# A change to a kernel

A Trainium2 kernel in Tile. Each change is traced through the code before it is run; then its result is given, and at the end why.

## The inputs

From the reference program:

~~~python
D_MODEL = 1024
BATCH = 1
SEQ = 512
DEPTH = 2
N_MIXERS = 4
DN_ALPHA = (2.0 * DEPTH) ** 0.25
DN_BETA = (8.0 * DEPTH) ** -0.25
LN_EPS = 1e-5
GDN_HEADS = 8
GDN_DK = D_MODEL // GDN_HEADS
GDN_DV = D_MODEL // GDN_HEADS
GDN_CONV = 4
GDN_CHUNK = 64
RET_HEADS = 4
RET_DK = D_MODEL // RET_HEADS
RET_DV = 2 * D_MODEL // RET_HEADS
RET_CHUNK = 128
RET_ROPE_BASE = 10000.0
GMLP_CHUNK = 128
GMLP_WIDTH = 2 * D_MODEL
GMLP_GROUPS = 8
SB_HEADS = 16
SB_DH = D_MODEL // SB_HEADS
SB_BLOCK = 128
FFN_HIDDEN = ((8 * D_MODEL // 3 + 255) // 256) * 256
FFN_CONV = 3
F32 = jnp.float32
DEPTH_2 = 1
HG_HEADS = 4
HG_HD = 128
HG_WIDTH = HG_HEADS * HG_HD
HG_CHUNK = 64
NSA_HEADS = 8
NSA_KV_HEADS = 2
NSA_HD = 64
NSA_GROUP = NSA_HEADS // NSA_KV_HEADS
NSA_WIDTH = NSA_HEADS * NSA_HD
NSA_KV_WIDTH = NSA_KV_HEADS * NSA_HD
N_BRANCH = 3
CMP_BLOCK = 32
CMP_STRIDE = 16
CMP_HIDDEN = 256
SLC_BLOCK = 64
SLC_TOPK = 16
SLC_Q_CHUNK = 64
WIN = 512
WIN_Q_BLOCK = 128
ROPE_DIM = NSA_HD // 4
def setup_inputs(seed=0):
    out = dict(first_inputs(seed))
    for name, value in second_inputs(seed + 1).items():
        if name != "x":
            out[name + "_2"] = value
    return out
def setup_inputs(seed=0):
    import zlib
    import numpy as np
    out = dict(_drawn_inputs(seed))
    spreads = {}
    factors = {'cond_b': 8.0,
     'ada_b': 4.429,
     'ffn_conv_b': 8.0,
     'gdn_norm_w': 8.0,
     'norm1_g_2': 6.833,
     'hg_norm_g_2': 22.073,
     'q_norm_g_2': 93.804,
     'k_norm_g_2': 30.593,
     'pe_cmp_2': 200.0,
     'norm2_g_2': 20.198,
     'conv_b_2': 20.775}
    for name, (base, spread) in spreads.items():
        noise = np.random.default_rng([zlib.crc32(name.encode()), seed]).standard_normal(out[name].shape)
        drawn = base * np.exp(spread * noise) if base else spread * noise
        out[name] = __import__('jax').numpy.asarray(drawn.astype(out[name].dtype))
    for name, factor in factors.items():
        out[name] = (out[name] * factor).astype(out[name].dtype)
    return out
~~~

## The kernel

This version passes the check below. Parts that the changes do not touch are left out, as marked.

~~~python
import math
from contextlib import ExitStack
from functools import partial
from itertools import chain, product
import numpy as np
import concourse.bass as bass
import concourse.tile as tile
from concourse import mybir
from concourse._compat import with_exitstack
import concourse._compat as _compat
def _warn_once_fixed(msg, *args, **kwargs):
    kwargs.pop("level", None)
# ... lines 13 to 23 left out
OP = mybir.AluOpType
# ... lines 25 to 27 left out
T = 512
D = 1024
FF = 2816
# ... lines 31 to 105 left out
def kernel_body(ctx: ExitStack, tc: tile.TileContext, a, out: bass.AP):
# ... lines 107 to 109 left out
    class Engine:
        def __init__(self, eng):
            self.eng, self.last, self.tail = eng, None, None
        def __getattr__(self, name):
            f = getattr(self.eng, name)
            def call(*args, **kw):
                r = f(*args, **kw)
                if strict[0] == 2:
                    if self.tail is not None and self.eng is not nc.tensor:
                        nosync(r, self.tail)
                    self.tail = r
                elif strict[0] and self.last is not None:
# ... lines 122 to 125 left out
    V, A, G, PE = [Engine(e) for e in (nc.vector, nc.scalar, nc.gpsimd, nc.tensor)]
# ... lines 127 to 129 left out
    cpool = ctx.enter_context(tc.tile_pool(name="cpool", bufs=1))
    wpool = ctx.enter_context(tc.tile_pool(name="wpool", bufs=1))
    apool = ctx.enter_context(tc.tile_pool(name="apool", bufs=1))
    tpool = ctx.enter_context(tc.tile_pool(name="tpool", bufs=1))
    psum = ctx.enter_context(tc.tile_pool(name="psum", bufs=1, space=PSUM))
# ... lines 135 to 137 left out
    def act(o, i, func, **kw):
        name = SETS.get(func)
        if name is None:
            return A.activation(o, i, func, **kw)
        if table[0] != name:
            load = A.preload_act_table_set(name)
            for u in table[2]:
                nosync(load, u)
            table[:3] = [name, load, []]
        r = A.activation(o, i, func, **kw)
        nosync(r, table[1])
        table[2].append(r)
        return r
    UK = 2
    NA, NZ, NB, NT, NQ, NS = 48, 8, 3, 6, 10, 12
    def at(dt=F32, name="at"):
# ... lines 154 to 164 left out
    def mmp(name="mm"):
        return psum.tile([P, T], F32, name=name, tag="mm", bufs=4)
    def psp(name="ps"):
        return psum.tile([P, T], F32, name=name, tag="ps", bufs=4)
# ... lines 169 to 207 left out
    for half, src in ((0, vec), (1, vecb)):
        pv = psp("pv")
        for k in range(3):
            PE.transpose(pv[:, k * P:(k + 1) * P], src[:, k * P:(k + 1) * P], ident)
# ... lines 212 to 216 left out
    def wload(src, k0, nk, c0):
        raw = wpool.tile([P, UK, 256], F32, name="wr", tag="wr", bufs=4)[:, :nk]
        SP.dma_start(raw, rows(src[k0 * P:(k0 + nk) * P, c0:c0 + 256]))
        return raw
    def wunit(src, k0, nk, c0):
        raw = ahead.pop((k0, c0)) if (k0, c0) in ahead else wload(src, k0, nk, c0)
# ... lines 223 to 225 left out
        hi = wpool.tile([P, UK, 256], F32R, name="wh", tag="wh", bufs=3)[:, :nk, :n]
# ... lines 227 to 247 left out
        pace[1] = PE.matmul(ps, w[1], h[0], start=False, stop=last)
    def skew(jobs):
        for t in range(max(len(j) + u for u, j in enumerate(jobs))):
            for u in range(len(jobs)):
                if 0 <= t - u < len(jobs[u]):
                    jobs[u][t - u]()
            yield
    def dense_fm(*args, **kw):
        for _ in dense_gen(*args, **kw):
            pass
    later = []
    ALL, HALF = slice(0, T), [slice(0, T // 2), slice(T // 2, T)]
    def dense_gen(hs, src, groups, evac, feed=None, split_last=False, late_low=False, mid=None):
        if callable(hs):
            hs = hs()
        kt = len(hs) if feed is None else 8
        def products(k, cells, ts=ALL, own=False):
            h = [x[:, ts] for x in hs[k]]
            start, end = k == 0 and (own or ts.start == 0), k == kt - 1 and (own or ts.stop == T)
            if gn or not late_low:
                for c, (ps, hi, lo) in enumerate(cells):
                    mm3(ps[:, ts], (hi, lo), h, start, end)
                    if mid and not gn:
                        mid(k, c)
                return
            for ps, hi, lo in cells:
                PE.matmul(ps[:, ts], hi, h[0], start=start, stop=False)
                PE.matmul(ps[:, ts], lo, h[0], start=False, stop=False)
            for ps, hi, lo in cells:
                pace[1] = PE.matmul(ps[:, ts], hi, h[1], start=False, stop=end)
        for gn, grp in enumerate(groups):
# ... lines 279 to 285 stand in the diff
            for k0 in range(0, kt, UK):
                nk = min(UK, kt - k0)
                halves = late_low and gn == 0 and k0 == 0
                if len(hs) <= k0:
                    feed(*[k0, 0][:1 + halves])
                quiet[0] = apart or (late_low and gn == 0)
                units = [partial(wunit, src, k0, nk, g[0]) for g in grp]
                us = first_units(units) if halves else [u() for u in units]
                hold[:] = []
                if apart and k0 >= kt - 2 * UK:
                    held += [(k0 + k, us[0][0][:, k], us[0][1][:, k]) for k in range(nk)]
                    continue
                for u, ts in enumerate(HALF if halves or apart else [ALL]):
                    if u and halves:
                        feed(k0, 1)
                        hold[:] = [table[7], table[4]]
                    for k in range(nk):
                        products(k0 + k, [(pss[u if apart else gi][n], hi[:, k, n * P:n * P + P],
                                           lo[:, k, n * P:n * P + P])
                                          for gi, (hi, lo) in enumerate(us) for n in range(2)], ts, apart)
                for x in later:
                    x[0] -= 1
                while later and later[0][0] <= 0:
                    later.pop(0)[1]()
                yield
            if held:
                for u, ts in enumerate(HALF):
                    for n in range(2):
                        for k, hi, lo in held:
                            products(k, [(pss[u][n], hi[:, n * P:n * P + P], lo[:, n * P:n * P + P])], ts, True)
                        while later:
                            later.pop(0)[1]()
                        evac(grp[0][1] * 2 + n, pss[u][n], ts)
                yield
                continue
            for _ in skew([evac(g[1] * 2 + n, pss[gi][n]) or [] for gi, g in enumerate(grp) for n in range(2)]):
                pass
    def dense_tm(hs, src, cols, evac, feed=None):
        kt = len(hs) if feed is None else 8
        ps = [psp("mmt") if feed and i in (1, 2) else mmp("mmt") for i in range(4)]
        for k0 in range(0, kt, UK):
            halves = len(hs) == k0 == 0
            if len(hs) <= k0:
                feed(*[k0, 0][:1 + halves])
            quiet[0] = bool(feed)
            units = [partial(wunit, src, k0, UK, c0) for c0 in cols]
            us = first_units(units) if halves else [u() for u in units]
            hold[:] = []
            for tiles in [[0, 1], [2, 3]] if halves else [range(4)]:
                if halves and tiles[0]:
                    feed(k0, 1)
                    hold[:] = [table[7], table[4]]
                for k, (u, (hi, lo)), i in product(range(k0, k0 + UK), enumerate(us), tiles):
                    ts = slice(i * P, (i + 1) * P)
                    o = ps[i][:, u * 256:u * 256 + 256]
                    hh, hl = hs[k][0][:, ts], hs[k][1][:, ts]
                    PE.matmul(o, hh, hi[:, k - k0], start=k + u == 0, stop=False)
                    PE.matmul(o, hh, lo[:, k - k0], start=False, stop=False)
                    pace[1] = PE.matmul(o, hl, hi[:, k - k0], start=False, stop=k == kt - 1 and u == len(us) - 1)
        for i in range(4):
            for u in range(len(cols)):
                evac[u](i, ps[i][:, u * 256:u * 256 + 256])
    def split(src, pool=None, names=("hh", "hl")):
        pool = pool or (at, at)
        hi, lo = pool[0](F32R, names[0]), pool[1](F32R, names[1])
# ... lines 351 to 360 stand in the diff
    first = []
# ... lines 362 to 368 stand in the diff
            hs += list(zip(*first))
        ts = HALF[half]
        his, los = [[x[:, ts] for x in f] for f in first]
        f = tt("hf")
        fs = [f[:, t_] for t_ in HALF]
        x0 = src(0, ts)
        table[4] = V.tensor_scalar(his[0], x0, ca(0), cb(0), op0=OP.mult, op1=OP.add)
        table[7] = act(fs[0], x0, AF.Identity, bias=cb(0), scale=ca(0))
        x1 = src(1, ts)
        act(his[1], x1, AF.Identity, bias=cb(1), scale=ca(1))
        V.tensor_sub(los[0], fs[0], his[0])
        if inner:
            inner()
        V.tensor_scalar(fs[1], x1, ca(1), cb(1), op0=OP.mult, op1=OP.add)
        table[3] = V.tensor_sub(los[1], fs[1], his[1])
    def rsqrt_newton(dst, y0, v, eps, tmp):
        V.scalar_tensor_tensor(tmp, y0, -0.5, y0, op0=OP.mult, op1=OP.mult)
        V.scalar_tensor_tensor(tmp, v, eps, tmp, op0=OP.add, op1=OP.mult)
        V.scalar_tensor_tensor(dst, tmp, 1.5, y0, op0=OP.add, op1=OP.mult)
    X = cpool.tile([P, 8, T], F32, name="X")
    ecol = cpool.tile([P, 8], F32, name="ecol")
    e2col = cpool.tile([P, 8], F32, name="e2col")
    act(e2col, col("c_2", 0, 8), AF.Silu)
    mod = [cpool.tile([P, 48], F32, name=f"mod{l}") for l in range(3)]
    def rows_to_cols(ps, nblk, dst, bias, nq=4):
        sb = tt("rowsb")
        act(sb[:, :nblk * P], ps[:, :nblk * P], AF.Copy)
        pt = psp("pt")
        for b in range(nblk):
            PE.transpose(pt[:, b * P:(b + 1) * P], sb[:, b * P:(b + 1) * P], ident)
        V.tensor_tensor(dst.rearrange("p (q b) -> p b q", b=nblk),
                        pt[:, :nblk * P].rearrange("p (b r) -> p b r", b=nblk)[:, :, 0:P:P // nq],
                        bias.rearrange("p (q b) -> p b q", b=nblk), op=OP.add)
    pc = psp("pc")
    for k in range(8):
# ... lines 404 to 410 left out
        else:
            cw = [zt(name="cw") for _ in range(2)]
            for hf in range(2):
                SP.dma_start(cw[hf], a["cond_w"][k * P:(k + 1) * P, hf * T:(hf + 1) * T])
# ... lines 415 to 437 left out
    def first_x(b):
        for k in (2 * b, 2 * b + 1):
            px = psp("px")
# ... lines 441 to 450 left out
    def first_sum(b):
        pa = psp("pa")
# ... lines 453 to 460 left out
    def first_rows(b, hs):
        pt = psp("pt")
# ... lines 463 to 469 left out
        for k in (2 * b, 2 * b + 1):
            hs.append(affine_split(X[:, k], sc1[:, k:k + 1], mod[0][:, k:k + 1]))
    sc1 = sm("sc1", 8)
    jobs, late, done, cnt, pace = [], [], [], [0], [1, None]
    def paced(ins):
        if pace[1] is not None:
# ... lines 476 to 478 left out
    def ada_jobs(w, e, m, bname, vecs):
        for v in vecs:
            for n in (2 * v, 2 * v + 1):
                acc = []
                for k0 in range(0, 8, 2):
                    jobs.append((w, e, m, bname, n, k0, acc))
    def ada_step():
        if jobs:
# ... lines 487 to 489 left out
            late.append((jobs.pop(0), aw))
        if len(late) > 1 or (late and not jobs):
            (w, e, m, bname, n, k0, acc), aw = late.pop(0)
            if k0 == 0:
                acc.append(wpool.tile([P, T], F32, name="adacc", tag="adacc", bufs=2))
# ... lines 495 to 498 left out
            if k0 == 6:
                done.append(acc[0])
                if n % 2:
                    v, ps = n // 2, psp("pad")
# ... lines 503 to 516 left out
    def out_x():
        for i in range(4):
            for hf in range(2):
                po = psp("po")
                for k in range(4):
                    PE.transpose(po[:, k * P:(k + 1) * P], X[:, hf * 4 + k, i * P:(i + 1) * P], ident)
                ob = tt("ob")
                if hf:
# ... lines 525 to 527 left out
                SP.dma_start(out[0, i * P:(i + 1) * P, hf * T:(hf + 1) * T], ob)
    def plus1(dst, src):
        V.tensor_scalar(dst, src, 1.0, None, op0=OP.add)
    def residual_norm(hs, src, gcol, more=None):
# ... lines 532 to 538 left out
        def shift():
            pm = psp("pm")
            PE.matmul(pm, ones, s1, start=True, stop=True)
            act(m0, pm, AF.Copy, scale=1.0 / 512)
            for i in range(4, 8):
                G.tensor_tensor(X[:, i], X[:, i], m0, op=OP.subtract)
        def squares(i):
# ... lines 546 to 549 left out
            if more:
                more(i, sq)
            if i:
                V.tensor_add(s2, s2, sq)
        def sums():
            for ts in HALF:
                p = st["p", ts.start] = psp("pst").rearrange("p (a t) -> p a t", a=2)
                PE.matmul(p[:, 0], ones, s1[:, ts], start=True, stop=False)
                PE.matmul(p[:, 1], ones, s2[:, ts], start=False, stop=False)
        def evac(j, ps, ts=ALL):
# ... lines 560 to 567 left out
            if j == 3:
                later.append([1, shift])
                for i in range(4):
                    later.append([2 + i, partial(squares, i)])
# ... lines 572 to 576 left out
            if j == 5:
                later.append([2, sums])
# ... lines 579 to 582 left out
            if more:
                more(j, sq, ts)
# ... lines 585 to 589 left out
        def start(half):
            ts = HALF[half]
            if not half:
                for t_, n in ((d2, "d2"), (dl, "dl"), (var, "var"), (y0, "y0"), (z, "z")):
                    t_.append(tt(n))
            p = st["p", ts.start]
            act(d2[0][:, ts], p[:, 0], AF.Square, scale=1.0 / D)
            act(dl[0][:, ts], p[:, 0], AF.Copy, scale=1.0 / D)
            V.scalar_tensor_tensor(var[0][:, ts], p[:, 1], 1.0 / D, d2[0][:, ts], op0=OP.mult, op1=OP.subtract)
            act(y0[0][:, ts], var[0][:, ts], AF.Ln, bias=eps_l)
        def sub(eng, j, ts):
            eng.tensor_tensor(X[:, j, ts], X[:, j, ts], dl[0][:, ts], op=OP.subtract)
        def estimate(half):
            ts = HALF[half]
            y, t_ = y0[0][:, ts], d2[0][:, ts]
            r = act(y, y, AF.Exp, scale=-0.5)
# ... lines 606 to 611 left out
            if not more:
# ... lines 613 to 615 left out
        def improve(half):
            ts = HALF[half]
            y, t_ = y0[0][:, ts], d2[0][:, ts]
            if not more:
# ... lines 620 to 631 left out
        dense_fm(hs, src, [[(g * 256, g)] for g in range(4)], evac, split_last=True)
# ... lines 633 to 637 left out
    def after_norm(norm, l, which, ml, sc, sh):
        (start, estimate, improve, final), y0, _ = norm
        o = (2 * l + which) * 8
        g, b = col("ln_g", o, 8), col("ln_b", o, 8)
        ca, cb = sm("ca", 8), sm("cb", 8)
        V.scalar_tensor_tensor(ca, mod[ml][:, sc * 8:sc * 8 + 8], 1.0, g, op0=OP.add, op1=OP.mult)
        V.scalar_tensor_tensor(cb, mod[ml][:, sc * 8:sc * 8 + 8], 1.0, b, op0=OP.add, op1=OP.mult)
        V.tensor_add(cb, cb, mod[ml][:, sh * 8:sh * 8 + 8])
        def affine():
            for j in range(8):
                r = G.tensor_scalar(X[:, j], X[:, j], g[:, j:j + 1], b[:, j:j + 1], op0=OP.mult, op1=OP.add)
                nosync(r, table[3])
        def scaled(j, ts=ALL):
            if j == 0:
                improve(ts.start > 0)
                return X[:, j, ts]
            if j == 1:
                final(ts.start > 0)
            r = V.tensor_mul(X[:, j, ts], X[:, j, ts], y0[:, ts])
            if j > 1:
                nosync(r, table[4])
            return X[:, j, ts]
        hs = []
        def feed(k0, half=None):
            if k0 == 0:
                strict[0] = 2
                if half:
                    estimate(1)
            feed_split(hs, k0, scaled, lambda j: ca[:, j:j + 1], lambda j: cb[:, j:j + 1], half,
                       None if half else lambda: start(1))
            strict[0] = False
            if k0 == 6:
                affine()
        return hs, feed
    def conv(ps, dst, taps, bias=None):
        K = len(taps)
        if bias is None:
            act(dst, ps, AF.Identity, scale=taps[K - 1])
        else:
            act(dst, ps, AF.Identity, scale=taps[K - 1], bias=bias)
# ... lines 678 to 688 stand in the diff
                     col("ffn_conv_b", l * 22 + j))
            def u1():
                if 8 <= j < 14:
                    if j % 2 == 0:
                        hidb[0] = bt(F32R, "ulb")
                    hl = hidb[0][:, j % 2]
                else:
                    hl = (zt if j >= 14 else at)(F32R, "ul")
                hid[j] = split(gate[j], (at, lambda *_: hl), ("uh", "ul"))
            if tag < 64:
                return [g0, lambda: act(gate[j], gate[j], AF.Silu)]
            return [lambda: V.tensor_mul(gate[j], gate[j], ps), u1]
        groups = [[(0, 0), (FF, 32)]]
        for g in range(1, 11):
            groups += [[(g * 256, g)], [(FF + g * 256, 32 + g)]]
        dense_fm(hs, a["ffn_up"][l], groups, ev, feed, late_low=True)
        g2 = gain_cols(l, 5)
        return residual_norm([hid[j] for j in range(22)], a["ffn_down"][l], g2, more)
    def gdn(hs, feed, mid):
        w = a["gdn_w_in"]
        kT, qT, zT, vt = {}, {}, {}, {}
        ssq = cpool.tile([P, 64], F32, name="ssq")
        def taps(j):
            return [col("gdn_conv_w", t_ * 24 + j) for t_ in range(4)]
        def transposed(src):
            pt = psp("ptr")
            for c in range(4):
                PE.transpose(pt[:, c * P:(c + 1) * P], src[:, c * P:(c + 1) * P], ident)
            return pt
        def ev(tag, ps):
# ... lines 719 to 745 left out
        dense_fm(hs, w, [[(1024, 0), (1280, 1), (1536, 2)], [(1792, 3)]], ev, feed, mid=mid)
        pab = mmp("pab")
        for k0 in range(0, 8, 4):
            abw = wpool.tile([P, UK, 256], F32, name="wr", tag="wr", bufs=4).rearrange(
                "p a b -> p (a b)").rearrange("p (k n) -> p k n", k=4)
# ... lines 751 to 763 left out
        act(u[:16], pab[:16], AF.Identity, bias=par[:16, 0:1], scale=misc[:16, 0:1])
        V.scalar_tensor_tensor(e1[:16], u[:16], -1.0, u[:16], op0=OP.mult, op1=OP.min)
        act(e1[:16], e1[:16], AF.Exp)
        act(e1[:16], e1[:16], AF.Ln, bias=1.0)
# ... lines 768 to 770 left out
        pab2 = psp("pab2")
# ... lines 772 to 775 left out
        gc, lb, row1, beta, egc, brg, glast, eglast, kdec, ngc = [cc[:, i] for i in range(10)]
        for dst, o in ((gc, 0), (lb, 64 + 8)):
# ... lines 778 to 782 left out
        act(beta, lb, AF.Exp)
        act(egc, gc, AF.Exp)
        pgl = psp("pgl")
# ... lines 786 to 790 left out
        def l2norm(o):
            ln = sm("lnr", 32)
            act(ln, ssq[:, o:o + 32], AF.Ln, bias=eps_r)
# ... lines 794 to 799 left out
        V.tensor_add(row1, gc, lb)
# ... lines 801 to 806 left out
        rc = qt("rc")
        for i, v in enumerate((row1, gc)):
            hi = rc[:, 32 * i:32 * i + 32]
            V.tensor_copy(hi.bitcast(F32R), v)
            V.tensor_sub(rc[:, 64 + 32 * i:96 + 32 * i], v, hi)
        prt = psp("prt")
        PE.transpose(prt[:, :P], rc, ident)
# ... lines 814 to 818 left out
        def decayed(h, lhs, rhs, roff, dst):
            pk = psp("pk")
            pr = psp("pr")
# ... lines 822 to 829 left out
            for c in range(4):
                j = h * 4 + c
                cs = slice(c * P, c * P + P)
                act(arg[:, cs], pr[:, cs], AF.Exp, bias=ngc[:, j:j + 1])
# ... lines 834 to 869 left out
        def four(f, lhs, rhs):
            pq = psp("pq")
# ... lines 872 to 910 left out
        def gated_norm(c):
# ... lines 912 to 916 left out
            def n1():
                act(ro, r2, AF.Ln, bias=eps_r)
                act(ro, ro, AF.Exp, scale=-0.5)
# ... lines 920 to 922 left out
            def scaled(h0):
                def f():
                    for h in range(h0, h0 + 2):
                        act(O[c, h], O[c, h], AF.Copy, scale=ro[:, h:h + 1])
                return f
            def turned(h0):
                def f():
                    kts["o", h0] = mmp("pto")
# ... lines 931 to 933 left out
            def gated(h):
                def f():
# ... lines 936 to 938 left out
                    if c == 3:
                        res.append(split(zT[h]))
# ... lines 941 to 944 left out
        def step(c, h):
            cs, j, h0 = slice(c * P, c * P + P), h * 4 + c, h // 4 * 4
            d = {}
            def s0():
                if h == h0 and c < 3:
                    pk = psp("pkt")
# ... lines 951 to 960 left out
                p1, p2 = mmp("sc1"), psp("sc2")
# ... lines 962 to 964 left out
                else:
# ... lines 966 to 970 left out
                    act(d["oi"], d["p"][3], AF.Copy, scale=egc[:, j:j + 1])
# ... lines 972 to 996 left out
        for t in range(len(steps) + 2):
# ... lines 998 to 1004 left out
            if t >= 9 and (t - 9) % 8 == 0:
                norms.append(gated_norm((t - 9) // 8))
# ... lines 1007 to 1012 left out
    def retention(hs, feed):
# ... lines 1014 to 1017 left out
        gam = [bt(name="gam") for _ in range(2)]
# ... lines 1019 to 1021 left out
        R, held = {}, {}
# ... lines 1023 to 1039 left out
        dense_fm(hs, w, [order[:2]] + [[o] for o in order[2:]], ev_qk, feed, late_low=True)
        AT = {}
        for h in range(4):
            tiles = [at(name="AT") for _ in range(2)]
            half = at(name="AT2") if h % 2 == 0 else half
            place = {0: tiles[0], 1: tiles[1][:, :384], 3: tiles[1][:, 384:], 2: half[:, (h % 2) * 256:(h % 2) * 256 + 256]}
            for j in range(4):
                n = T - j * P
                ps = psp("rsc")
# ... lines 1049 to 1054 left out
        def ev_v(cc):
            def f(i, ps):
                h, hf = cc // 2, cc % 2
                if hf == 0:
                    vv[i, h] = at(name="rv")
                act(vv[i, h][:, hf * 256:hf * 256 + 256], ps, AF.Copy)
# ... lines 1061 to 1070 left out
        for h in range(4):
            o = []
            st, mv, rsd, tm = sm("bst", 24), sm("bmv", 8), sm("brs", 4), sm("btm", 4)
            for i in range(4):
                po = psp("rpo")
# ... lines 1076 to 1081 left out
                o.append(oi)
            act(rsd, mv[:, 1:8:2], AF.Ln, bias=eps_r)
            act(rsd, rsd, AF.Exp, scale=-0.5)
# ... lines 1085 to 1087 left out
            for d in range(4):
                pt = psp("rpt")
# ... lines 1090 to 1093 left out
                res.append(split(g))
        return res
    def rms_split(gname, sc, sh, pr):
        ca = sm("ca", 8)
        V.scalar_tensor_tensor(ca, mod[2][:, sc * 8:sc * 8 + 8], 1.0, col(gname, 0, 8), op0=OP.add, op1=OP.mult)
        var, y0, tm = tt("var"), tt("y0"), tt("tm")
        hs = []
# ... lines 1101 to 1106 left out
        def feed(k0, half=None):
            if k0 == 0:
                ts = HALF[half]
                act(var[:, ts], pr[half], AF.Copy, scale=1.0 / D)
                act(y0[:, ts], pr[half], AF.Ln, bias=eps_r, scale=1.0 / D)
                table[6] = act(y0[:, ts], y0[:, ts], AF.Exp, scale=-0.5)
                rsqrt_newton(y0[:, ts], y0[:, ts], var[:, ts], eps_r, tm[:, ts])
            feed_split(hs, k0, row, lambda j: ca[:, j:j + 1], lambda j: mod[2][:, sh * 8 + j:sh * 8 + j + 1], half)
        return hs, feed
    def norm_norm():
        g, b = col("ln_g", 24, 8), col("ln_b", 24, 8)
        cs_ = qt("nncols")[:, :64].rearrange("p (a b) -> p a b", a=8)
        g2, gb, b2, ca, gca, bca = [cs_[:, i] for i in range(6)]
# ... lines 1120 to 1125 left out
        pc_ = psp("pnn")
# ... lines 1127 to 1134 left out
        def more(j, sq, ts=ALL):
            if j == 4:
                ada_finish()
                V.scalar_tensor_tensor(ca, mod[2][:, 8:16], 1.0, col("norm1_g_2", 0, 8), op0=OP.add, op1=OP.mult)
                V.tensor_mul(gca, ca, g)
                V.tensor_mul(bca, ca, b)
# ... lines 1141 to 1145 left out
            if j == 7:
                if ts.start == 0:
                    p.extend([mmp("pn") for _ in range(3)])
                for i in range(3):
                    PE.matmul(p[i][:, ts], ones, S[i][:, ts], start=True, stop=True)
        def finish(stats, y0, dl):
            start, estimate, _, final = stats
            y1, yy = at(name="y1"), at(name="yy")
            hs = []
            def rms(ts):
# ... lines 1156 to 1161 left out
                act(y1_, v, AF.Ln, bias=sc_[:, 3:4])
                act(y1_, y1_, AF.Exp, scale=-0.5)
                rsqrt_newton(y1_, y1_, v, sc_[:, 3:4], tm)
                V.tensor_mul(yy[:, ts], y0_, y1_)
            def row(j, f, ts):
                c = tt("nc")[:, ts]
                act(c, y1[:, ts], AF.Identity, bias=mod[2][:, j:j + 1], scale=bca[:, j:j + 1])
                V.tensor_mul(f, X[:, j, ts], yy[:, ts])
                V.scalar_tensor_tensor(f, f, gca[:, j:j + 1], c, op0=OP.mult, op1=OP.add)
            def feed(k0, half=None):
                ts = ALL if half is None else HALF[half]
# ... lines 1173 to 1178 left out
                for j in (k0, k0 + 1):
                    if not half:
                        hs.append((at(F32R, "hh"), at(F32R, "hl")))
                    f = tt("hf")[:, ts]
# ... lines 1183 to 1189 left out
            return hs, feed
        return more, finish
    def residual_gen(hs, src, gi, squares=None):
        s2 = tt("s2") if squares is not None else None
        sqs = {}
        def evac(j, ps, ts=ALL):
            V.scalar_tensor_tensor(X[:, j, ts], ps[:, ts], mod[2][:, gi * 8 + j:gi * 8 + j + 1], X[:, j, ts],
                                   op0=OP.mult, op1=OP.add)
            if squares is None:
# ... lines 1199 to 1205 left out
            if j == 5:
                def sums():
                    for t_ in HALF:
                        squares.append(psp("prms")[:, t_])
                        PE.matmul(squares[-1], ones, s2[:, t_], start=True, stop=False)
                later.append([1, sums])
            if j > 5:
                PE.matmul(squares[ts.start > 0], ones, sq[:, ts], start=False, stop=j == 7)
        return dense_gen(hs, src, [[(g * 256, g)] for g in range(4)], evac, split_last=squares is not None)
    def residual2(*args):
        for _ in residual_gen(*args):
            pass
    def ffn2(hs, feed):
        gate, hid, hidb = {}, {}, {}
        def taps(j):
            return [col("conv_w_2", t_ * 44 + j) for t_ in range(3)], col("conv_b_2", j)
        def ev(tag, ps):
            j = tag % 64
            acc = tt("facc")
            def g1():
                gate[j] = acc
                act(acc, acc, AF.Silu)
            def u2():
                if 8 <= j < 14:
                    if j % 2 == 0:
                        hidb[0] = bt(F32R, "ulb")
                    hl = hidb[0][:, j % 2]
                else:
                    hl = (zt if j >= 14 else at)(F32R, "ul")
                hid[j] = split(gate[j], (at, lambda *_: hl), ("uh", "ul"))
            if tag < 64:
                return [lambda: conv(ps, acc, *taps(j)), g1]
            return [lambda: conv(ps, acc, *taps(22 + j)),
                    lambda: G.tensor_tensor(gate[j], gate[j], acc, op=OP.mult), u2]
        groups = [[(0, 0), (FF, 32)]]
        for g in range(1, 11):
# ... lines 1242 to 1248 stand in the diff
        V.tensor_copy(posf, posi)
        inv = cst("inv")
        ang, rn, rs, rc = [cpool.tile([P, 4, 8], F32, name="rope%d" % i) for i in range(4)]
        V.tensor_tensor(ang, posf.unsqueeze(2).to_broadcast([P, 4, 8]), inv.unsqueeze(1).to_broadcast([P, 4, 8]),
                        op=OP.mult)
        magic = 12582912.0
        V.tensor_scalar(rn, ang, 1.0 / (2.0 * math.pi), magic, op0=OP.mult, op1=OP.add)
        V.tensor_scalar(rn, rn, magic, None, op0=OP.subtract)
        c1 = 6.28125
        c2 = float(np.float32(np.floor((2.0 * math.pi - c1) * 2.0 ** 19) / 2.0 ** 19))
        c3 = 2.0 * math.pi - c1 - c2
        for cv in (c1, c2, c3):
            V.scalar_tensor_tensor(ang, rn, -cv, ang, op0=OP.mult, op1=OP.add)
        V.tensor_scalar(rc, ang, math.pi / 2, None, op0=OP.add)
        V.tensor_scalar(rn, rc, math.pi, None, op0=OP.is_gt)
        V.scalar_tensor_tensor(rc, rn, -2.0 * math.pi, rc, op0=OP.mult, op1=OP.add)
        pi_ = 3.1415925
        for r_ in (ang, rc):
            V.tensor_scalar(r_, r_, pi_, -pi_, op0=OP.min, op1=OP.max)
        act(rs, ang, AF.Sin)
        act(rc, rc, AF.Sin)
        gq = cpool.tile([P, 64], F32, name="gq")
        gk = cpool.tile([P, 192], F32, name="gk")
# ... lines 1272 to 1277 stand in the diff
        paced(V.tensor_tensor(ltm, l0, l1, op=OP.max))
        V.tensor_sub(lb, l0, ltm)
        V.tensor_sub(olb, l1, ltm)
        act(lb, lb, AF.Exp)
        act(olb, olb, AF.Exp)
        V.tensor_add(olb, olb, lb)
        V.reciprocal(olb, olb)
# ... lines 1285 to 1294 stand in the diff
        def ev_h(tag, ps):
            kind, h = tag // 8, tag % 8
            if kind == 0:
                z, e = tt("hz"), tt("he")
                hk[h], hb[h] = at(name="hk"), at(name="hb")
                def s0():
                    act(z, ps, AF.Copy)
                    V.scalar_tensor_tensor(e, z, -1.0, z, op0=OP.mult, op1=OP.min)
                    act(e, e, AF.Exp)
                def s1():
                    act(e, e, AF.Ln, bias=1.0)
                    V.scalar_tensor_tensor(e, z, 0.0, e, op0=OP.min, op1=OP.subtract)
                    V.tensor_sub(hk[h], e, z)
                def s2():
                    act(hk[h], hk[h], AF.Exp, bias=lnolb[:, h:h + 1])
                    act(e, e, AF.Exp)
                def s3():
                    act(e, e, AF.Ln, bias=lb[:, h:h + 1], scale=olb[:, h:h + 1])
                    V.tensor_tensor_scan(hb[h], keep, e, 0.0, op0=OP.mult, op1=OP.add)
                return [s0, s1, s2, s3]
            elif kind == 1:
                hq[h] = at(name="hq")
                act(hq[h], ps, AF.Silu)
            else:
                hg[h] = zt(name="hg")
                act(hg[h], ps, AF.Silu)
        K, VV, Q = {}, {}, {}
        ssn = cpool.tile([P, 56], F32, name="ssn")
        rn_ = cpool.tile([P, 56], F32, name="rnn")
        ssk, ssq_, rnk, rnq = ssn[:, :24], ssn[:, 24:], rn_[:, :24], rn_[:, 24:]
        def ev_kv(br):
# ... lines 1326 to 1336 left out
                    sq = tt("nsq")
                    G.tensor_tensor(sq[:, :384], K[i][:, :384], K[i][:, :384], op=OP.mult)
                    V.tensor_reduce(ssk[:, i * 6:i * 6 + 6], sq[:, :384].rearrange("p (n d) -> p n d", d=64),
                                    axis=AX.X, op=OP.add)
            return f
        def ev_q(hf):
            def f(i, ps):
                if hf == 0:
                    Q[i] = at(name="nQ")
                act(Q[i][:, hf * 256:(hf + 1) * 256], ps, AF.Copy)
                if hf == 1:
                    sq = tt("nsq")
                    G.tensor_tensor(sq, Q[i], Q[i], op=OP.mult)
                    V.tensor_reduce(ssq_[:, i * 8:i * 8 + 8], sq.rearrange("p (n d) -> p n d", d=64),
                                    axis=AX.X, op=OP.add)
            return f
        def nsa_norm(ss, r_):
            n = ss.shape[1]
            V.tensor_scalar(ss, ss, 1.0 / 64, None, op0=OP.mult)
            act(r_, ss, AF.Ln, bias=eps_r)
            act(r_, r_, AF.Exp, scale=-0.5)
            rsqrt_newton(r_, r_, ss, eps_r, sm("ntm", n))
        def rope(x3, n, i):
            cb = rc[:, i, :].unsqueeze(1).to_broadcast([P, n, 8])
            sb = rs[:, i, :].unsqueeze(1).to_broadcast([P, n, 8])
            ts = [sm("rp%d" % u)[:, :n * 8].rearrange("p (n d) -> p n d", d=8) for u in range(4)]
            V.tensor_tensor(ts[0], x3[:, :, 0:8], cb, op=OP.mult)
            V.tensor_tensor(ts[1], x3[:, :, 8:16], sb, op=OP.mult)
            V.tensor_tensor(ts[2], x3[:, :, 8:16], cb, op=OP.mult)
            V.tensor_tensor(ts[3], x3[:, :, 0:8], sb, op=OP.mult)
# ... lines 1367 to 1372 stand in the diff
        pg = mmp("png")
        for k0 in range(0, 8, 4):
            gw = wpool.tile([P, UK, 256], F32, name="wr", tag="wr", bufs=4).rearrange(
                "p a b -> p (a b)").rearrange("p (k n) -> p k n", k=4)
            V.memset(gw, 0.0)
            SP.dma_start(gw[:, :, :24], rows(w[k0 * P:(k0 + 4) * P, 3328:3352]))
            hi, lo = split_unit(gw.rearrange("p k n -> p (k n)").rearrange("p (a b) -> p a b", a=2), 2, 256)
            hi, lo = [x.rearrange("p a b -> p (a b)").rearrange("p (k n) -> p k n", k=4) for x in (hi, lo)]
            for k in range(4):
                mm3(pg, (hi[:, k], lo[:, k]), hs[k0 + k], k0 + k == 0, k0 + k == 7)
        gz, ge = tt("ngz"), tt("nge")
        act(gz[:32], pg[:32], AF.Copy)
        dense_fm(hs, w, [[(512, 0), (768, 1)]], ev_h)
        V.scalar_tensor_tensor(ge[:32], gz[:32], -1.0, gz[:32], op0=OP.mult, op1=OP.min)
        act(ge[:32], ge[:32], AF.Exp)
        act(ge[:32], ge[:32], AF.Ln, bias=1.0)
        V.scalar_tensor_tensor(ge[:32], gz[:32], 0.0, ge[:32], op0=OP.min, op1=OP.subtract)
        act(ge[:32], ge[:32], AF.Exp)
        pgt = psp("pgt")
        for i in range(4):
            PE.transpose(pgt[:, i * 32:i * 32 + 32], ge[:32, i * P:(i + 1) * P], ident[:32, :32])
        gates = qt("gates").rearrange("p (i n) -> p i n", i=4)
        V.tensor_copy(gates, pgt[:, :128].rearrange("p (i n) -> p i n", i=4))
        V.tensor_scalar(gates[:, 0, 0:24:3], gates[:, 0, 0:24:3], misc[:, 1:2], None, op0=OP.mult)
        nsa_norm(ssk, rnk)
        bsel = qt("bsel").rearrange("p (b d) -> p b d", b=2)
        V.memset(bsel, 0.0)
        for br in range(2):
            V.memset(bsel[:, br, 2 + 2 * br:4 + 2 * br], 1.0)
        KT1 = [wpool.tile([P, 2, T], F32R, name="KT1", tag="adaw", bufs=2) for _ in range(2)]
        KT2 = [bt(F32R, "KT2") for _ in range(2)]
        xk = [[at(name="xcmp").rearrange("p (l n) -> p l n", n=64) for _ in range(2)] for _ in range(2)]
        yts = []
        for kv in range(2):
            yts.append(at(name="ycmp"))
        for i in range(4):
# ... lines 1409 to 1411 left out
            for g in range(2):
                V.tensor_tensor(k4[:, :, g, :], k4[:, :, g, :], gk.rearrange("p (b d) -> p b d", b=3), op=OP.mult)
# ... lines 1414 to 1419 left out
            pc_ = psp("pcmp")
# ... lines 1421 to 1436 left out
            for src, dst in ((kh, KT1), (kl, KT2)):
                pk = psp("pkt")
                for n in range(4):
                    PE.transpose(pk[:, n * P:(n + 1) * P], src[:, n * P:(n + 1) * P], ident)
# ... lines 1441 to 1450 left out
        for i in range(4):
            q3 = Q[i].rearrange("p (n d) -> p n d", d=64)
            V.tensor_tensor(q3, q3, b3(rnq[:, i * 8:i * 8 + 8], 64), op=OP.mult)
            V.tensor_tensor(q3, q3, gq.unsqueeze(1).to_broadcast([P, 8, 64]), op=OP.mult)
            rope(q3, 8, i)
            for g in range(2):
# ... lines 1457 to 1461 left out
                pq = psp("pqT")
# ... lines 1463 to 1466 left out
        def ev_hi(hf):
            def f(i, ps):
                if hf == 0:
                    hv[i] = at(name="hv")
                act(hv[i][:, hf * 256:hf * 256 + 256], ps, AF.Copy)
            return f
        for hf in range(2):
            dense_tm(hs, w, [1024 + hf * 256], [ev_hi(hf)])
# ... lines 1475 to 1477 left out
        def compress():
# ... lines 1479 to 1489 left out
            pw = psp("pw1")
            for k0 in range(0, 16, 2):
                raw = []
                for kv in range(2):
                    raw.append(wpool.tile([P, UK, 256], F32, name="wr", tag="wr", bufs=4))
# ... lines 1495 to 1503 left out
            ph = psp("pch")
# ... lines 1505 to 1509 left out
            for kv in range(2):
                w2.append(wpool.tile([P, UK, 256], F32, name="wr", tag="wr", bufs=4)[:, :, :128].rearrange(
# ... lines 1512 to 1515 left out
            pk2, pv2 = psp("pk2"), psp("pv2")
# ... lines 1517 to 1532 left out
        def hgrn_head(h):
# ... lines 1534 to 1538 left out
            def job(l):
# ... lines 1540 to 1548 left out
                def s1():
                    xv, = views(d[l])
                    act(xv[:, :, 1, :], xv[:, :, 1, :], AF.Exp)
                    act(xv[:, :, 0, :], xv[:, :, 0, :], AF.Exp, scale=-1.0)
# ... lines 1553 to 1556 left out
                def s3():
                    pl = d["p", l] = mmp("hpl")
# ... lines 1559 to 1566 left out
            def state():
# ... lines 1568 to 1580 left out
                def s3():
                    pt = mmp("hpt")
# ... lines 1583 to 1586 left out
                def s4():
                    pS = mmp("hpS")
# ... lines 1589 to 1598 left out
            def out():
                ss, r_, tm = sm("hss", 4), sm("hr", 4), sm("htm", 4)
                def o0():
                    d["po"] = mmp("hpo")
# ... lines 1603 to 1616 left out
                def o3():
                    act(r_, ss, AF.Ln, bias=eps_r)
                    act(r_, r_, AF.Exp, scale=-0.5)
                def o4():
                    rsqrt_newton(r_, r_, ss, eps_r, tm)
                def o5():
                    for c in range(4):
                        cs = slice(c * P, c * P + P)
                        act(d["o"][:, cs], d["o"][:, cs], AF.Copy, scale=r_[:, c:c + 1])
                def o6():
                    pt2 = mmp("hpt2")
# ... lines 1628 to 1655 left out
        mxs = [at(name="nmx") for _ in range(2)]
# ... lines 1657 to 1662 left out
        def score_stream():
            for turn, (g, i) in enumerate(turns):
# ... lines 1665 to 1671 left out
                for r0 in range(0, 4, w):
                    for br in range(2):
                        ps = mmp("nsm")
# ... lines 1675 to 1684 left out
                pc_ = mmp("nsc")
# ... lines 1686 to 1700 left out
                pm = mmp("nmt")
# ... lines 1702 to 1717 left out
        def item(g, i, b, j, den, setup):
# ... lines 1719 to 1721 left out
            def s0():
# ... lines 1723 to 1725 left out
                ps = psp("nst")
# ... lines 1727 to 1741 left out
            def s1():
                if j == 0:
                    den["po"] = psp("npo")[:, :260].rearrange("p (r d) -> p r d", r=4)
# ... lines 1745 to 1753 left out
            def s2():
# ... lines 1755 to 1758 left out
                if b == 0:
                    for r in range(4):
                        act(acc[:, r], po[:, r, :64], AF.Copy, scale=t_[:, r, b:b + 1])
# ... lines 1762 to 1768 left out
        def gather(g):
            for kt in range(2):
                pt = mmp("nog")
# ... lines 1772 to 1777 left out
                nout.append((hi, lo))
# ... lines 1779 to 1799 left out
        for n_, _ in enumerate(compress()):
            next(hd, None)
        side = chain(hd, residual_gen(lambda: [hout[h] for h in range(4)], a["w_out_2"][0], 2))
        for _ in attention(score):
            next(side, None)
        for _ in side:
            pass
        strict[0] = False
        return nout
    hs = []
    def feed(k0):
        if k0 == 0:
            first_sum(0)
            first_x(0)
            first_rows(0, hs)
    def mid(k, c):
        b = k // 2 + 1
        if b > 3:
            return
        if k % 2 == 0 and c == 0:
            first_x(b)
        elif k % 2 == 0 and c == 5:
            first_sum(b)
        elif k % 2 and c == 1:
            first_rows(b, hs)
    hs = gdn(hs, feed, mid)
    y0 = residual_norm(hs, a["gdn_w_out"], gain_cols(0, 2))
    ada_finish()
    hf = after_norm(y0, 0, 0, 0, 4, 3)
    pace[0] = 3
    ada_jobs(a["ada_w"][0], ecol, mod[0], "ada_b0", range(5, 6))
    ada_jobs(a["ada_w"][1], ecol, mod[1], "ada_b1", range(2))
    y0 = ffn(0, *hf)
    ada_finish()
    hf = after_norm(y0, 0, 1, 1, 1, 0)
    ada_jobs(a["ada_w"][1], ecol, mod[1], "ada_b1", range(2, 6))
    ada_jobs(a["w_ada_2"][0], e2col, mod[2], "b_ada_2", range(6))
# ... lines 1837 to 1846 stand in the diff
    ffn2(*rms_split("norm2_g_2", 4, 3, squares))
    out_x()
_USED = ["x", "cond_w", "ada_w", "ffn_up", "ffn_down", "gdn_w_in", "gdn_a_log", "gdn_dt_bias", "gdn_w_out",
         "ret_w_in", "ret_w_out", "positions_2", "w_ada_2", "w_in_2", "q_norm_g_2", "k_norm_g_2",
         "w_cmp1_2", "w_cmp2_2", "w_out_2", "w_up_2", "w_down_2"]
def build(inputs):
    import concourse.bacc as _bacc
    import concourse.tile as _tile
    nc = _bacc.Bacc("TRN2", target_bir_lowering=False, num_devices=1)
    inp = {n: np.ascontiguousarray(np.asarray(inputs[n])) for n in _USED}
    parts = []
    for name, k in VEC:
        v = np.asarray(inputs["ada_b"])[int(name[-1])] if name in ("ada_b0", "ada_b1") else np.asarray(inputs[name])
        parts.append(v.reshape(k, P))
    parts.append(np.zeros((VROWS - sum(k for _, k in VEC), P), np.float32))
    inp["vec"] = np.concatenate(parts, 0)
    inp["consts"], inp["imask"] = shape_constants()
    arrays, a = {}, {}
    for n, v in inp.items():
        arrays[f"in_{n}_dram"] = v
        a[n] = nc.dram_tensor(f"in_{n}_dram", v.shape, mybir.dt.from_np(v.dtype), kind="ExternalInput").ap()
    out = nc.dram_tensor("out_0_dram", (1, T, D), F32, kind="ExternalOutput").ap()
    with _tile.TileContext(nc) as tc:
        kernel_body(tc, a, out)
    return nc, arrays
def kernel(**inputs):
    from concourse.bass_utils import run_bass_kernel_spmd as _run
    nc, arrays = build(inputs)
    r = _run(nc, [arrays], core_ids=[0])
    return r.results[0]["out_0_dram"]
~~~

## The check

Each version is built for the chip and then run in the instruction-level simulator with its race detector on. The run must end, and the outputs must be finite and agree with the reference within bounds. A version can fail by a data race, a semaphore race, a deadlock, NaN or inf, wrong values, a read of memory that it has not written, or a refusal by the build. The simulator fills memory that was never written with NaN and refuses most reads of bytes that still belong to an earlier tile. Tile gives a tile its slot at its first write; tiles of one tag take their slots in the order in which the code first writes them, while other ready work may be reordered; a deadlock over slots is found when the kernel is built.

## Change 1, to the kernel above

~~~diff
--- before.py
+++ after.py
@@ -279,7 +279,7 @@
             pss = []
             apart = split_last and gn == len(groups) - 1
             for g in grp:
-                pss.append([(mmp if len(pss) < 2 else psp)() for _ in range(2)])
+                pss.append([(mmp if len(pss) < 2 and not (late_low and gn == 1) else psp)() for _ in range(2)])
             if apart:
                 pss.append([psp() for _ in range(2)])
             held = []
@@ -351,10 +351,13 @@
         act(hi, src, AF.Copy)
         table[5] = V.tensor_sub(lo, src, hi)
         return hi, lo
-    def affine_split(src, ca, cb):
+    def affine_split(src, ca, cb, eng=None):
         hi, lo = at(F32R, "hh"), at(F32R, "hl")
         f = tt("hf")
-        act(f, src, AF.Identity, bias=cb, scale=ca)
+        if eng is A:
+            act(f, src, AF.Identity, bias=cb, scale=ca)
+        else:
+            V.tensor_scalar(f, src, ca, cb, op0=OP.mult, op1=OP.add)
         act(hi, src, AF.Identity, bias=cb, scale=ca)
         table[3] = V.tensor_sub(lo, f, hi)
         return hi, lo
@@ -362,7 +365,7 @@
     def feed_split(hs, k0, src, ca, cb, half=None, inner=None):
         if k0:
             for j in (k0, k0 + 1):
-                hs.append(affine_split(src(j), ca(j), cb(j)))
+                hs.append(affine_split(src(j), ca(j), cb(j), A if j % 2 >= 2 else None))
             return
         if half == 0:
             first[:] = [[at(F32R, "hh") for _ in range(2)], [at(F32R, "hl") for _ in range(2)]]
@@ -678,11 +681,13 @@
         for s in range(1, K):
             V.scalar_tensor_tensor(dst[:, s:], ps[:, :T - s], taps[K - 1 - s], dst[:, s:],
                                    op0=OP.mult, op1=OP.add)
-    def ffn(l, hs, feed, more=None):
+    def ffn(l, hs, feed, more=None, aside=None):
         gate = {}
         hid, hidb = {}, {}
         def ev(tag, ps):
             j = tag % 64
+            if aside and tag == 6:
+                aside()
             def g0():
                 gate[j] = tt("fgate")
                 conv(ps, gate[j], [col("ffn_conv_w", l * 66 + t_ * 22 + j) for t_ in range(3)],
@@ -1242,7 +1247,7 @@
             groups += [[(g * 256, g)], [(FF + g * 256, 32 + g)]]
         dense_fm(hs, a["w_up_2"][0], groups, ev, feed, late_low=True)
         residual2([hid[j] for j in range(22)], a["w_down_2"][0], 5)
-    def small_tables():
+    def rope_tables():
         posi = cpool.tile([P, 4], I32, name="posi")
         paced(SP.dma_start(posi, a["positions_2"].rearrange("o (i p) -> p (o i)", p=P)))
         posf = cpool.tile([P, 4], F32, name="posf")
@@ -1272,6 +1277,8 @@
         paced(SP.dma_start(gq, a["q_norm_g_2"].to_broadcast([P, 64])))
         paced(SP.dma_start(gk, a["k_norm_g_2"].rearrange("o b d -> o (b d)").to_broadcast([P, 192])))
         V.tensor_scalar(gq, gq, 0.125, None, op0=OP.mult)
+        return rs, rc, gq, gk
+    def gate_bounds():
         lbc = cpool.tile([P, 4, 4], F32, name="lbc")
         l0, l1 = col("lb_logits_2", 0, 4), col("lb_logits_2", 4, 4)
         lb, olb, lnolb, ltm = [lbc[:, i] for i in range(4)]
@@ -1285,10 +1292,10 @@
         V.tensor_mul(lb, lb, olb)
         V.tensor_scalar(olb, lb, -1.0, 1.0, op0=OP.mult, op1=OP.add)
         act(lnolb, olb, AF.Ln)
-        return rs, rc, gq, gk, lb, olb, lnolb
+        return lb, olb, lnolb
     def mixer2(hs, feed):
         w = a["w_in_2"][0]
-        rs, rc, gq, gk, lb, olb, lnolb = tables
+        rs, rc, gq, gk = tables
         imask = bt(I32, "imask").rearrange("p a (l t) -> p (a l) t", t=P)
         SP.dma_start(imask, a["imask"])
         hq, hk, hb, hg, hv = {}, {}, {}, {}, {}
@@ -1367,6 +1374,7 @@
             V.tensor_sub(x3[:, :, 0:8], ts[0], ts[1])
             V.tensor_add(x3[:, :, 8:16], ts[2], ts[3])
         dense_tm(hs, w, [2560, 2816], [ev_kv(0), ev_kv(1)], feed)
+        lb, olb, lnolb = gate_bounds()
         dense_tm(hs, w, [3072], [ev_kv(2)])
         for hf in range(2):
             dense_tm(hs, w, [2048 + hf * 256], [ev_q(hf)])
@@ -1837,10 +1845,10 @@
     hs = retention(*hf)
     y0 = residual_norm(hs, a["ret_w_out"], gain_cols(1, 2))
     hf = after_norm(y0, 1, 0, 1, 4, 3)
-    tables = small_tables()
     more, finish = norm_norm()
     pace[0] = 2
-    ys = ffn(1, *hf, more)
+    tables = []
+    ys = ffn(1, *hf, more, lambda: tables.extend(rope_tables()))
     hs = mixer2(*finish(*ys))
     squares = []
     residual2(hs, a["w_out_2"][0, T:], 2, squares)
~~~

### Trace

1. The diff in order.
- `dense_gen`: group 1 of a `late_low` call takes its PSUM tiles from tag `ps` rather than `mm` (4 banks each).
- `affine_split`: new `eng`; `f` comes from `V.tensor_scalar` unless `eng is A`.
- `feed_split`: passes `A if j % 2 >= 2 else None`.
- `ffn`: new `aside`, called at tag 6.
- `small_tables` is split into `rope_tables` (posi, posf, ang, rs, rc, gq, gk) and `gate_bounds` (lbc).
- `mixer2`: unpacks four tables and calls `gate_bounds()` after its first `dense_tm`.
- Bottom: `tables = []`, filled by a lambda given to `ffn(1, ...)`.

2. PSUM counts for the FFN. Group 0 is `[(0, 0), (FF, 32)]`, with `len(pss)` 0 then 1, so it takes four `mm` tiles. Group 1 is `[(256, 1)]`: formerly two `mm`, now two `ps`. Group 2, `[(FF + 256, 33)]`, takes two `mm`, and so on to the last of the 21 groups. Each tile is one [128, 512] fp32 bank, and 4 + 4 = 8 banks is unchanged.

3. Can the two `ps` tiles wait for ever on older `ps` tiles? Before the FFN these are the two `pst` tiles of `sums`. `start(0)` and `start(1)` read them, and `feed(0, 0)` and `feed(0, 1)` issue those calls at `k0 == 0` of group 0. Those reads need no group 1 matmul. For `rms_split` the `prms` tiles are read by `feed` at the same place. Both pairs are free before group 1 needs its slots.

4. Does anything else take `ps` while group 1 holds two? `ada_step` opens one `psp("pad")` at a time, and two slots remain for it. Its place inside `wunit` is left out. Group 1's evacuation in the FFN is `conv(ps, gate[j], ...)`, reading PSUM into an SBUF `fgate` with no further `ps` tile. `ev_qk` of retention is left out; its group 1 is one pair, again leaving two of four slots, and the printed `rpo`, `rsc` and `rpt` tiles come later in code order. No cycle appears in the printed lines.

5. Accumulation in the moved banks: for gn = 1, `products` goes through `mm3` with `start = k == 0`, `end = k == 7` and `ts` = ALL. Each tile owns a whole bank, so another group's first matmul cannot clear its written bits. The zero region is one 2 KiB bank by the quadrants written, as the Trainium skill's PSUM page states. That part closes.

6. `affine_split` on VectorE: `V.tensor_scalar(f, src, ca, cb, op0=OP.mult, op1=OP.add)`. `src` is in SBUF, [128, 512] fp32; `ca` and `cb` are [128, 1] fp32 columns of `ca`, `cb`, `sc1` or `mod`. The Trainium skill's VectorE page requires two pointer scalars to share a dtype, and both are fp32. All operands start at partition 0, so no quadrant mismatch arises.

7. The condition `j % 2 >= 2` is never true: j = 2 gives 0, j = 3 gives 1, j = 7 gives 1. Hence every tile uses V. Is that wrong? `f` remains src·ca + cb. `hi` still comes from `act(hi, src, AF.Identity, ...)` rounded to F32R, and `lo = f - hi`. VectorE may round the product separately while ScalarE fuses, a difference near 2^-24 relative; hi + lo reconstructs `f` either way. The first half tiles already mix the engines this way. Values stay well inside a bound meant for a whole network.

8. Ordering: `feed` sets `strict[0] = 2` only at `k0 == 0` and clears it after `feed_split`, so the V calls for j = 2 get no chained `nosync` edges from it. For j = 2 the V sequence is `tensor_mul(X[:, 2], ...)`, `tensor_scalar(f)`, `tensor_sub(lo)`; the ACT sequence is just `hi`. `lo` needs `f`, earlier on V, and `hi`, which depends on the multiply. No edge points backwards. `table[3]` is the `tensor_sub`, and `affine()` on G orders itself behind it; the in-place rewrite of X also depends on the new V read through tracked accesses. `f` is a `tt` tile first written at the same place in code order as before. No race or cycle follows.

9. When does `aside` run? `ev(tag, ps)` gets `g[1] * 2 + n`. Group 0 gives 0, 1, 64, 65; `[(768, 3)]` gives 6, 7. The up half with 35 gives 70, 71. So tag 6 occurs once, in `ffn(1)`; `ffn(0)` passes no `aside`. The call is `ffn(1, *hf, more, lambda)` with `hf` being (hs, feed), so `more` and `aside` bind correctly.

10. Inside `rope_tables`: it uses cpool tiles under distinct names and `cst("inv")`, whose definition is left out but which was already read after retention. No `tt` or PSUM slot is taken, so the pending `fgate` writes keep their order. `paced(SP.dma_start(posi, ...))` points at an already issued matmul, whose weights were loaded by earlier DMAs. Nothing waits on itself.

11. The `Sin` activations now fall between `Silu` ones. `act` compares `table[0]` and, where the set differs, preloads the new set behind all uses in `table[2]`, and it ties the new activation behind the load. A function missing from the active set would give garbage silently, as the Trainium skill's ScalarE page warns, but the page adds that this is normally prevented by a load put before every activation that needs one.

12. Names: `rope_tables` returns four tiles, `tables.extend` stores four, and `mixer2` unpacks four. Python calls `ffn` fully before `mixer2`, so the list is filled. `tables = []` precedes the lambda's call.

13. `gate_bounds` writes `lb`, `olb`, `lnolb` after the `[2560, 2816]` pass. Their first printed reader is `ev_h` kind 0, in `dense_fm(hs, w, [[(512, 0), (768, 1)]], ev_h)`, which comes after q and `png`. `ev_kv` evacuates K and V; its left-out lines could hardly use decay bounds. The `ltm` tensor op is paced behind the finished pass's last matmul, and its inputs are the persistent `col` columns. `lbc` is still one [128, 4, 4] cpool tile, so storage does not grow.

14. Weighing: the riskiest new access is the pair of `ps` tiles of group 1, closed by `start(1)` freeing the statistics banks in group 0. The reordered tables have writers before readers, and the VectorE form of `f` is legal and equal in value. Only left-out `ev_qk` lines leave a small doubt. The forecast is a pass.

Verdict before the run: it passes the check (chance of passing: 88 in 100).

### Result

The version passed the check.

## Why change 1 passed

A near version deadlocked:

~~~text
DeadlockException: Deadlock detected!
Tile mm_281 (needed by I-375, InstMatmult from kernel.py::116) is waiting for a slot of tag 'mm' (without tag= or offset=, a tile's tag is its name) of pool 'psum' (bufs=4); all of that tag's slots are held by mm_277, mm_278, mm_279, mm_280.
Tile wh_609 (needed by I-611, InstActivation from kernel.py::116) is waiting for a slot of tag 'wh' (without tag= or offset=, a tile's tag is its name) of pool 'wpool' (bufs=3); all of that tag's slots are held by wh_339, wh_429, wh_525.
[cut]
~~~

From that version to this one:

~~~diff
--- before.py
+++ after.py
@@ -280,5 +280,5 @@
             apart = split_last and gn == len(groups) - 1
             for g in grp:
-                pss.append([(mmp if gn != 1 or len(groups[0]) < 2 else psp)() for _ in range(2)])
+                pss.append([(mmp if len(pss) < 2 and not (late_low and gn == 1) else psp)() for _ in range(2)])
             if apart:
                 pss.append([psp() for _ in range(2)])
~~~

The line most easily broken is the tile choice `(mmp if len(pss) < 2 and not (late_low and gn == 1) else psp)()`, because `gdn` also uses `dense_gen`. Its group 0 is `[(1024, 0), (1280, 1), (1536, 2)]`: three column pairs, so six PSUM tiles. All six accumulate over k = 0 to 7 before any `evac`. Tag `mm` has four slots. `len(pss) < 2` gives the first two pairs four `mm` tiles and the third pair two `ps` tiles, which leaves two `ps` slots for `first_x`, `first_sum` and `first_rows`, called by `feed` and `mid`.

The near version tested `gn != 1 or len(groups[0]) < 2`. That is true for every tile of group 0, so all six asked for `mm`. The message fits: `mm_281` waits while `mm_277` to `mm_280` hold all four slots, and none of those can be evacuated before the group ends. It does not name the call; `gdn` is likely, since no other printed call has a group of three. The wait of `wh_609` on three held `wh` tiles is likely the same stall seen from the weight side.

The rule comes from the code's `bufs=4` and the message: tiles live together under one tag may not exceed its slots. In the passing version, `not (late_low and gn == 1)` moves only one pair, two tiles, to `ps`.

The trace in hindsight. The forecast was right. Steps 2 to 4 carried it with slot counts for the FFN and retention, but `gdn`'s six-tile group, where the near version deadlocked, was never counted. Step 3 is false in "`feed(0, 0)` and `feed(0, 1)` issue those calls": the half 0 feed passes `lambda: start(1)`, the half 1 feed passes `None` and calls `estimate(1)`, and no printed line calls `start(0)`. Step 3 also counts only the two `pst` tiles as older `ps` tiles: the last group of `residual_norm` runs with `split_last=True` and takes two more through `pss.append([psp() for _ in range(2)])`, which its own `evac` calls read. Step 14 names the `ps` pair of group 1 as the riskiest place and misses `len(pss) < 2`. Step 4 rested on left-out lines of `ev_qk` and of `wunit`, and step 13 guessed at `ev_kv`. The pass settles those doubts for the build and the simulator; a chip was not run.

To carry over. When a change alters which PSUM tag a shared matmul routine uses, count the tiles live at once per tag for every caller's widest group, including callers the change was not aimed at.
